# Hybrid attention, mLSTM, MLP and expert-lookup network over 256 tokens

A Trainium2 kernel in Tile, and a series of changes to it. Each change is traced through the code, then its result is given.

`Weights` streams [128, 2048] weight tiles from DRAM, splits them into high and low F32R parts, and each product is formed from three matmuls accumulated in PSUM (by `three` in `prod_t`). While `prod_t` and `prod_m` write these products, `tick` advances Python generators held in three `lanes`; the generators write the attention, mLSTM and helper instructions between the matmuls. A lane starts its next generator only when the one at its head is exhausted, so lanes 0 and 1 have at most one started generator each. Working tiles share few slots: two for `L`, four PSUM banks for `ac`, three for `raw`. Dependences between tiles and the wait for a free slot order the engines, inside `tc.manual_schedule()`.

## The inputs

The reference program's inputs, by name, type and shape:

~~~text
x: float32 [1, 256, 1024]
norm_mix_g: float32 [2, 1024]
w_in: float32 [2, 1024, 6664]
conv_w: float32 [2, 4, 1024]
conv_b: float32 [2, 1024]
b_igate: float32 [2, 4]
b_fgate: float32 [2, 4]
mlstm_norm_g: float32 [2, 1024]
attn_sinks: float32 [2, 16]
rel_bias: float32 [32, 16]
w_branch_m: float32 [2, 1024, 1024]
w_branch_a: float32 [2, 1024, 1024]
w_out: float32 [2, 1024, 1024]
norm_mlp_g: float32 [2, 1024]
w_up: float32 [2, 1024, 4096]
w_down: float32 [2, 4096, 1024]
final_norm_g: float32 [1024]
norm1_g_2: float32 [1, 1024]
w_in_2: float32 [1, 1024, 5120]
w_out_moba_2: float32 [1, 512, 1024]
w_out_sb_2: float32 [1, 512, 1024]
w_mix_out_2: float32 [1, 1024, 1024]
norm2_g_2: float32 [1, 1024]
peer_w_q_2: float32 [1, 1024, 2048]
peer_sub_keys_2: float32 [1, 8, 2, 128, 128]
peer_u_2: float32 [1, 16384, 1024]
peer_v_2: float32 [1, 16384, 1024]
final_norm_g_2: float32 [1024]
~~~

## The kernel

This version passes the check below. Parts that the changes do not touch are left out, as marked.

~~~python
import math
from collections import deque
import numpy as np
import concourse.bass as bass
import concourse.tile as tile
from concourse import mybir
F32 = mybir.dt.float32
F32R = mybir.dt.float32r
F16 = mybir.dt.float16
U32 = mybir.dt.uint32
AF = mybir.ActivationFunctionType
OP = mybir.AluOpType
PSUM = bass.MemoryType.PSUM
D = 1024
T = 256
KT = 8
EPS = 1e-6
NEG = -1e30
BW = 15
PR = (1.25, 1.65, 1.6, 1.5)
PZ = 2
GI = 3
LOOK, LAG, HI, LO, RAW = 4, 1, 6, 5, 3
FIRST, PIECE = 4, 512
NC = 32
NS, NA, NX, NB = 52, 60, 84, 96
KB = 0.61
GS = 2.0 ** 15
PK_G = 0
PK_CW = 56
PK_CB = PK_CW + 64
PK_BG = PK_CB + 16
PK_SK = PK_BG + 4
PK_WG = PK_SK + 32
PK_N = PK_WG + 320
C_ID = 0
C_IO = 128
C_TRI = 256
C_CM = 384
C_ZM = 640
C_OH = 1024
C_ON = 1408
C_N = 1792
Q_HEADS = [(j, 4 + j) if j < 4 else (4 + j, 8 + j) for j in range(8)]
# ... lines 45 to 95 left out
def lay_out(inp):
# ... lines 97 to 101 left out
    def tk(w, j):
        k = w.shape[0] // 128
        n = 16 // k
        b = w[:, j * n * 128:(j + 1) * n * 128].reshape(k, 128, n, 128)
        return b.transpose(1, 2, 0, 3).reshape(128, 2048)
    def mk(w, c0, nc, k0):
        nk = 2048 // nc
        b = w[k0 * 128:(k0 + nk) * 128, c0:c0 + nc].reshape(nk, 128, nc)
        return b.transpose(1, 0, 2).reshape(128, 2048)
    order = plan()
    wst = np.empty((len(order), 128, 2048), np.float32)
    waq = [f["w_in"][l][:, offs["aq"] + aqcols] for l in range(2)]
    wba = [f["w_branch_a"][l][aqcols] for l in range(2)]
# ... lines 115 to 152 left out
    def colv(a):
        return a.reshape(-1, 128).T
# ... lines 155 to 202 left out
class Weights:
    def __init__(self, nc, pool, wst, order):
        self.nc, self.pool, self.wst, self.order = nc, pool, wst, order
        self.raw, self.his, self.halves = {}, {}, {}
        self.loaded = self.split = self.done = self.used = 0
    def load(self):
        if self.loaded < len(self.order):
            t = self.pool.tile([128, 2048], F32, name="raw", tag="raw", bufs=RAW)
            n = 1024 if self.loaded < FIRST else 2048
            for o in range(0, 2048, n):
                self.nc.sync.dma_start(t[:, o:o + n], self.wst[self.loaded][:, o:o + n])
            self.raw[self.loaded] = t
            self.loaded += 1
    def load_first(self, between):
        t = self.pool.tile([128, 2048], F32, name="raw", tag="raw", bufs=RAW)
        self.nc.sync.dma_start(t[:, :1024], self.wst[0][:, :1024])
        between()
        self.nc.sync.dma_start(t[:, 1024:], self.wst[0][:, 1024:])
        self.raw[0] = t
        self.loaded = 1
    def pieces(self, i):
        n = 1024 if i >= FIRST else PIECE
        return [slice(j, j + n) for j in range(0, 1024, n)]
    def first(self):
        p, h = divmod(self.split, 2)
        while self.loaded <= p:
            self.load()
        hi = self.pool.tile([128, 1024], F32R, name="whi", tag="whi", bufs=HI)
        for s in self.pieces(self.split):
            self.nc.scalar.copy(hi[:, s], self.raw[p][:, h * 1024:(h + 1) * 1024][:, s])
        self.his[self.split] = hi
        self.split += 1
    def second(self):
        p, h = divmod(self.done, 2)
        hi = self.his.pop(self.done)
        lo = self.pool.tile([128, 1024], F32R, name="wlo", tag="wlo", bufs=LO)
        for s in self.pieces(self.done):
            self.nc.vector.tensor_sub(lo[:, s], self.raw[p][:, h * 1024:(h + 1) * 1024][:, s], hi[:, s].bitcast(F32))
        self.halves[self.done] = (hi, lo)
        self.done += 1
        if h == 1:
            del self.raw[p]
            self.load()
    def pump(self, upto):
        n = 2 * len(self.order)
        while self.split < min(upto, n) or self.done < min(upto - LAG, n):
            if self.split < min(upto, n) and self.split <= self.done + LAG:
                self.first()
            else:
                self.second()
    def get(self, nm):
        assert self.order[self.used // 2][0] == nm, (self.order[self.used // 2], nm)
        self.pump(self.used + 1 + LOOK)
        r = self.halves.pop(self.used)
        self.used += 1
        return r
    def get_all(self, nm, n):
        self.pump(self.used + 2 + LOOK)
        r = [self.halves.pop(self.used + i) for i in range(n)]
        self.used += n
        assert self.order[(self.used - 1) // 2][0] == nm
        return r
def body(tc, wst, xt, pk_d, cst_d, alibi_d, mg_d, fg_d, sk_d, rb_d, out):
    nc = tc.nc
    with tc.tile_pool(name="main", bufs=1) as sp, tc.tile_pool(name="wk", bufs=1) as wk, \
            tc.tile_pool(name="ws", bufs=1) as wp, tc.tile_pool(name="ps", bufs=1, space=PSUM) as ps, \
            tc.tile_pool(name="dr", bufs=1, space=bass.MemoryType.DRAM) as dr, tc.manual_schedule():
        pools = {}
        def slot(tag, dt=F32, n=2048):
            return pools["at"].tile([128, n], dt, name=tag, tag=tag)
        ws = Weights(nc, wp, wst, plan())
        mm, act, dve = nc.tensor.matmul, nc.scalar.activation, nc.vector
        def bank(tag, n):
            return ps.tile([128, 512], F32, name=tag, tag=tag, bufs=n)
        def mmb():
            return bank("mm", 3)
        def acb():
            return bank("ac", 4)
        def sdb():
            return bank("sd", 1)
        def v3(t, a, b, off=0):
            return t[:, off:off + a * b].rearrange("p (a b) -> p a b", a=a)
        def cat(o, n):
            return pools["cst"][:, o - 256:o - 256 + n]
        def r8(tag):
            return v3(slot(tag, F32R), 8, T)
        XR = sp.tile([128, NB - NX, T], F32, name="X")
        X = XR[:, :8]
        nc.scalar.preload_act_table_set("exp_and_others")
        ws.load_first(lambda: [nc.sync.dma_start(X[:, 2 * j:2 * j + 2], v3(xt, 2, T, off=512 * j)) for j in range(4)])
        pk = wk.tile([128, PK_N], F32, name="pk")
        nc.scalar.dma_start(pk[:, :PK_CW], pk_d[:, :PK_CW])
        cst = wk.tile([128, 256], F32, name="cst")
        ws.load()
        ws.load()
        nc.sync.dma_start(pk[:, PK_CW:], pk_d[:, PK_CW:])
        nc.sync.dma_start(cst, cst_d[:, :256])
        ident = cst[:, C_ID:C_ID + 128]
        iota = cst[:, C_IO:C_IO + 128]
        ones = wk.tile([128, 256], F32, name="ones")
        dve.memset(ones, 1.0)
        warm = sdb()
        for _ in range(5):
            mm(warm[:, :T], ones[:, :128], ones, start=True, stop=True)
        mhalf = wk.tile([128, 2], F32, name="mhalf")
        dve.memset(mhalf, -0.5)
        lanes = [deque(), deque(), deque()]
        clock = [0, 0.0, 1.0, 0.0, 1.0]
        pending = []
        def advance(lane):
            while lane:
                try:
                    next(lane[0])
                    return
                except StopIteration:
                    lane.popleft()
        def tick():
            clock[1] += clock[2]
            while clock[1] >= 1:
                clock[1] -= 1
                clock[0] ^= 1
                advance(lanes[clock[0]])
            clock[3] += clock[4]
            while clock[3] >= 1:
                clock[3] -= 1
                advance(lanes[2])
        def weave(gens, budget):
            gens, left = deque(gens), budget
            while gens:
                g = gens.popleft()
                try:
                    left -= next(g)
                except StopIteration:
                    continue
                gens.append(g)
                if left <= 0:
                    left += budget
                    yield
        def table_act(t, func):
            act(t, t, func)
            clock[1] -= PZ
        def idle(n):
            for _ in range(n):
                yield
        def start(gens, rate):
            clock[2] = rate
            for i, g in enumerate(gens):
                lanes[i % 2].append(g)
            return gens
        def finish(gens):
            while any(g.gi_frame is not None for g in gens):
                for lane in lanes:
                    advance(lane)
        def drain(which=(0, 1, 2)):
            while any(lanes[i] for i in which):
                for i in which:
                    advance(lanes[i])
        def flush(n=99):
            while pending and n:
                pending.pop(0)()
                n -= 1
        def three(out_ap, hi, lo, ah, al, first, last):
            mm(out_ap, hi, ah, start=first, stop=False, skip_group_check=True)
            mm(out_ap, hi, al, start=False, stop=False, skip_group_check=True)
            mm(out_ap, lo, ah, start=False, stop=last, skip_group_check=True)
        def prod_t(nm, act_parts, done, n, nk=KT, outer=(), k2=False, mid=None, keep=False, more=False):
            if k2:
                ah, al = [{k: t[:, k // 2, k % 2] for k in range(nk)} for t in act_parts]
            else:
                ah, al = [{k: t[:, k] for k in range(nk)} for t in act_parts]
            def step(p, b, w, k, o):
                s = slice(o * 128, o * 128 + 128)
                three(p[:, b * T:b * T + T], w[0][:, s], w[1][:, s], ah[k], al[k], k == 0 and b == 0, k == nk - 1)
            def first(k):
                if k % 2:
                    flush(1)
            for j in range(n):
                p = acb() if (mid or more) and j > 1 - more else mmb()
                if nk == KT and j in outer:
                    w = ws.get_all(nm, 2)
                    for k in range(nk):
                        for b in range(2):
                            step(p, b, w[b], k, k)
                        first(k)
                        if k % 2 and k < 7:
                            tick()
                elif nk == KT:
                    for b in range(2):
                        w = ws.get(nm)
                        for k in range(nk):
                            step(p, b, w, k, k)
                            first(k)
                            if k == 3 or (k == 7 and b == 0):
                                tick()
                else:
                    w = ws.get(nm)
                    for b in range(2):
                        for k in range(nk):
                            step(p, b, w, k, b * nk + k)
                            first(k)
                        if b == 0:
                            tick()
                if j == 0 and mid:
                    nop = [lambda: None]
                    pending.extend(nop * mid[2] + [mid[0]] + nop * mid[3] + [mid[1]])
                pending.append(lambda j=j, p=p: done(j, p))
                tick()
            if not keep:
                flush()
        def prod_m(nm, act_parts, done, n, nc_):
            ah, al = act_parts
            kh = 1024 // nc_
            for j in range(n):
                p = [mmb(), mmb()]
                for h in range(KT // kh):
                    hi, lo = ws.get(nm)
                    for t in range(2):
                        o = p[t][:, :nc_]
                        for kk in range(kh):
                            k = h * kh + kk
                            s = slice(kk * nc_, (kk + 1) * nc_)
                            a, b = ah[:, k, t * 128:t * 128 + 128], al[:, k, t * 128:t * 128 + 128]
                            mm(o, a, hi[:, s], start=k == 0, stop=False)
                            mm(o, a, lo[:, s], start=False, stop=False)
                            mm(o, b, hi[:, s], start=False, stop=k == KT - 1)
                        if h == 0 and t == 0:
                            flush()
                        if h < KT // kh - 1 or t == 0:
                            tick()
                pending.append(lambda j=j, p=p: done(j, p))
                tick()
            flush()
        def parts(hi, lo, src):
            nc.scalar.copy(hi, src)
            dve.tensor_sub(lo, src, hi.bitcast(F32))
        def b2(t):
            return t[:, None, :].to_broadcast([128, 2, T])
        H = [sp.tile([128, 8, T], F32R, name=n) for n in ("Hh", "Hl")]
        acc = XR[:, 8:10].rearrange("p a b -> p (a b)")
        Rb, Rb8 = XR[:, 10], XR[:, 11]
        rt = wk.tile([128, 2], F32, name="rt")
        gff = wk.tile([128, 8], F32, name="gff")
        def exp_ln():
            nc.scalar.preload_act_table_set("natural_log_exp_and_others")
        def gain(i):
            return pk[:, PK_G + 8 * i:PK_G + 8 * i + 8]
        def sum_sq(a, g=None):
            sq = None
            for j in range(4):
                new = wk.tile([128, 512], F32, name="sq", bufs=2) if j else a
                if g is None:
                    act(v3(new, 2, T), X[:, 2 * j:2 * j + 2], AF.Square)
                else:
# ... lines 456 to 465 left out
        def norm_pair(j, g):
            for k in (2 * j, 2 * j + 1):
                act(H[0][:, k], X[:, k], AF.Identity, scale=g[:, k:k + 1])
            for k in (2 * j, 2 * j + 1):
                dve.scalar_tensor_tensor(H[1][:, k], X[:, k], g[:, k:k + 1], H[0][:, k].bitcast(F32),
                                         op0=OP.mult, op1=OP.subtract)
# ... lines 472 to 483 left out
        def token_sums(*accs):
            p = sdb()
            for i, a in enumerate(accs):
                for t in range(2):
                    mm(p[:, 2 * i + t:2 * i + t + 1], a[:, t * 128:t * 128 + 128], ones[:, :1], start=True, stop=True,
                       skip_group_check=True)
            return p
        def over_tokens(p, o, r):
            for t in range(2):
                mm(p[:, o + t * 128:o + t * 128 + 128], r[:, t:t + 1].to_broadcast([128, 128]), ident, start=True,
                   stop=True, skip_group_check=True)
        def rsqrt(a):
            nc.gpsimd.tensor_tensor(a, a, mhalf[:, :a.shape[1]], op=OP.pow)
        def rsqrt_mean(out, sums, n=D):
            dve.tensor_scalar(out, sums, 1.0 / n, EPS, op0=OP.mult, op1=OP.add)
            rsqrt(out)
        def mean_a():
            finish(sums)
            rsqrt_mean(rt, token_sums(acc)[:, :2])
        def mean_b():
            p = sdb()
            over_tokens(p, 0, rt)
            dve.tensor_copy(Rb, p[:, :T])
            act(Rb8, p[:, :T], AF.Copy, scale=0.125)
        mean_r = (mean_a, mean_b, 6, 3)
        mean_0 = (mean_a, mean_b, 9, 4)
        def mean_r2(acc2):
            r1 = wk.tile([128, 4], F32, name="r1")
# ... lines 512 to 519 left out
            def b():
# ... lines 521 to 525 left out
                r1b = pools["at"].tile([128, T], F32, name="r1b", tag="junk")
                dve.tensor_copy(r1b, p[:, T:])
                def rest():
                    for k in range(KT):
                        dve.scalar_tensor_tensor(X[:, k], X[:, k], gain(6)[:, k:k + 1], r1b, op0=OP.mult, op1=OP.mult)
                        if k % 2:
                            yield
                lanes[2].append(rest())
            return a, b, 11, 5
        BT = []
        def bias_load():
            BT.extend(v3(slot(f"BT{i}"), 8, T) for i in range(2))
            rb = wk.tile([32, 16], F32, name="rb")
            nc.sync.dma_start(rb, rb_d)
            oh, row = [pools["at"].tile([128, 768], F32, name="oh", tag="L", bufs=2) for _ in range(2)]
            nc.sync.dma_start(oh, cst_d[:, C_OH:])
            return rb, oh, row[:16, :384]
        def bias_table(rb, oh, row):
# ... lines 544 to 548 left out
            d = dr.tile([16, n, 384], F32, name="toep")
            nc.gpsimd.dma_start(d, row[:, None, :].to_broadcast([16, n, 384]))
            for i in range(2):
                for a in range(0, 128, n):
                    src = bass.AP(tensor=d.tensor, offset=d.offset + 8 * i * n * 384 + 127 - a,
                                  ap=[[383, n], [n * 384, 8], [1, 256]])
                    nc.gpsimd.dma_start(BT[i][a:a + n], src)
            yield
        OW = ((0, 128), (128, 256))
        def scores(j, Q, K, kblk, stick):
            p = [acb(), acb()]
            rows = [slice(64 * e, 64 * e + 64) for e in range(2)]
            if stick:
                for e, r in enumerate(rows):
                    mm(p[e][:, :T], K[r, kblk, :128], Q[r, j], start=True, stop=True)
                for e, r in enumerate(rows):
                    mm(p[e][:, T:384], K[r, kblk, 128:], Q[r, j, 128:], start=True, stop=True, skip_group_check=True)
            else:
                for e, r in enumerate(rows):
                    mm(p[e][:, :128], Q[r, j, :128], K[r, kblk, :128], start=True, stop=True)
                for e, r in enumerate(rows):
                    mm(p[e][:, 128:384], Q[r, j, 128:], K[r, kblk], start=True, stop=True, skip_group_check=True)
            return p
        def values(j, P, V, vcol, Y):
            p = acb()
            rows = [slice(64 * e, 64 * e + 64) for e in range(2)]
            cols = [slice(vcol + 64 * e, vcol + 64 * e + 64) for e in range(2)]
            for e in range(2):
                mm(p[rows[e], :T], V[:, 0, cols[e]], P[:, e, :T], start=True, stop=False, skip_group_check=True)
            for e in range(2):
                mm(p[rows[e], 128:T], V[:, 1, cols[e]], P[:, e, T:], start=False, stop=True, skip_group_check=True)
            yield
            nc.scalar.copy(Y[0][:, j], p[:, :T])
            yield
            dve.tensor_sub(Y[1][:, j], p[:, :T], Y[0][:, j].bitcast(F32))
            yield
        def soft_pair(j, Q, K, V, kblk, bias, sink, Y):
            at = pools["at"]
            sm = at.tile([128, 5, 2, 2], F32, name="sm", bufs=2)
            p = scores(j, Q, K, kblk, False)
            yield
            L = at.tile([128, 2, 384], F32, name="L", bufs=2)
            for e in range(2):
                for b, (o, w) in enumerate(OW):
                    dve.tensor_tensor_reduce(L[:, e, o:o + w], p[e][:, o:o + w], bias(e)[:, 256 - w:], 1.0,
                                             NEG if sink is None else sink[:, e:e + 1], op0=OP.add, op1=OP.max,
                                             accum_out=sm[:, 0, e, b:b + 1])
            dve.tensor_scalar_mul(sm[:, 1], sm[:, 0], -1.0)
            yield
            for e in range(2):
                for b, (o, w) in enumerate(OW):
                    act(L[:, e, o:o + w], L[:, e, o:o + w], AF.Exp, bias=sm[:, 1, e, b:b + 1],
                        accum_out=sm[:, 2, e, b:b + 1])
                if sink is not None:
                    act(sm[:, 3, e], sm[:, 1, e], AF.Exp, bias=sink[:, e:e + 1])
                yield
            if sink is not None:
                dve.tensor_add(sm[:, 2], sm[:, 2], sm[:, 3])
            dve.reciprocal(sm[:, 4], sm[:, 2])
            for b, (o, w) in enumerate(OW):
                l = L[:, :, o:o + w]
                dve.tensor_tensor(l, l, sm[:, 4, :, b:b + 1].to_broadcast([128, 2, w]), op=OP.mult)
            yield
            p = [acb(), acb()]
            for e in range(2):
                for i in range(3):
                    nc.tensor.transpose(p[e][:, i * 128:i * 128 + 128], L[:, e, i * 128:i * 128 + 128], ident)
            yield
            for e in range(2):
                nc.scalar.copy(L[:, e], p[e][:, :384])
            yield
            yield from values(j, L, V, 128 * kblk, Y)
        def stick_pair(j, Q, K, V, s, sums, Y):
            p = scores(j, Q, K, j, True)
            yield
            z = pools["at"].tile([128, 2, 384], F32, name="L", bufs=2)
            for e in range(2):
                dve.tensor_tensor(z[:, e], p[e][:, :384], cat(C_ZM, 384), op=OP.add)
            dve.scalar_tensor_tensor(s, z, -1.0, z, op0=OP.mult, op1=OP.min)
            yield
            act(s, s, AF.Exp)
            act(s, s, AF.Ln, bias=1.0)
            yield
            dve.scalar_tensor_tensor(s, z, 0.0, s, op0=OP.max, op1=OP.add)
            yield
            tri, one, hl = sums
            nc.scalar.copy(hl[:, 0], s)
            yield
            dve.tensor_sub(hl[:, 1], s, hl[:, 0].bitcast(F32))
            yield
            pa, pb = [acb()[:, :2 * n].rearrange("p (e t) -> p e t", e=2) for n in (T, 128)]
            for i in range(2):
                mm(pa, tri, hl[:, i, :, :T], start=i == 0, stop=False, skip_group_check=True)
            for i in range(2):
                mm(pa[:, :, 128:], one, hl[:, i, :, T:], start=False, stop=i == 1, skip_group_check=True)
            for i in range(2):
                mm(pb, tri, hl[:, i, :, T:], start=i == 0, stop=i == 1, skip_group_check=True)
            yield
            dve.tensor_tensor(z[:, :, :T], z[:, :, :T], pa, op=OP.subtract)
            dve.tensor_tensor(z[:, :, T:], z[:, :, T:], pb, op=OP.subtract)
            yield
            act(z, z, AF.Exp)
            yield
            yield from values(j, z, V, 128 * j, Y)
        def mixer(l):
            CV, MQt, MV, MOt = slot("CV", n=8 * 259), slot("MQ"), slot("MV", n=8 * 257), slot("MO")
            MQ, MO = v3(MQt, 8, T), v3(MOt, 2, 1024)
            AQ, KV = v3(slot("AQ"), 8, T), slot("KV")
            GBt = slot("GB")
            GB = v3(GBt, 8, T)
            HA = (r8("HA"), r8("HB"))
            AK, AV = v3(KV, 2, T), v3(KV, 2, 256, off=512)
# ... lines 661 to 665 left out
            wg = [pools["at"].tile([128, 160], F32R, name=n, tag="hm", bufs=2) for n in ("wgh", "wgl")]
            def ev_scaled(dst, r):
                def f(j, p):
                    dve.tensor_tensor(dst[:, 2 * j:2 * j + 2], v3(p, 2, T), b2(r), op=OP.mult)
                return f
            if l == 0:
                lanes[2].append(bias_table(*bias))
            prod_t("aq", H, ev_scaled(AQ, Rb8), 4, outer=(0,) if l else (), mid=mean_r if l else mean_0)
            parts(wg[0], wg[1], pk[:, PK_WG + 160 * l:PK_WG + 160 * l + 160])
            prod_t("ak", H, ev_scaled(AK, Rb), 1)
            def ev_av(j, p):
                for t in range(2):
                    act(AV[:, t], p[t][:, :256], AF.Copy, scale=rt[:, t:t + 1])
            prod_m("av", H, ev_av, 1, 256)
            G = acc[:4].rearrange("p (a b) -> p a b", a=2)
# ... lines 681 to 689 left out
            acol = wk.tile([128, 2, 4], F32, name="acol")
            expm = wk.tile([128, 2, 4], F32, name="expm")
            nM = pools["at"].tile([4, T], F32, name="nM")
            nMd = dr.tile([4, T], F32, name="nMd", bufs=2)
            def gates():
                ig, F = G[:, 0], G[:, 1]
                ww = pools["at"].tile([128, 2, T], F32, name="ww", tag="hm", bufs=2)
# ... lines 697 to 716 left out
                for t in range(2):
                    s = slice(t * 128, t * 128 + 128)
                    nc.tensor.transpose(p[:, 4 * t:4 * t + 4], ig[:, s], ident[:4, :4])
                    nc.tensor.transpose(p[:, 8 + 4 * t:12 + 4 * t], w2[:, s], ident[:4, :4])
                dve.tensor_copy(acol, v3(p, 2, 4))
                act(expm, v3(p, 2, 4, off=8), AF.Exp)
                dve.scalar_tensor_tensor(expm, expm, EPS, expm, op0=OP.mult, op1=OP.mult)
                yield
            c = PK_SK + 16 * l
            exp_ln()
            swa = start([soft_pair(j, AQ, AK, AV, j // 4, lambda e, j=j: BT[j // 4][:, 2 * (j % 4) + e],
                                   pk[:, c + 2 * j:c + 2 * j + 2], HA) for j in range(8)], PR[0])
            dve.memset(CVx[:, :, :3], 0.0)
            def ev_mqk(j, p):
                dve.tensor_tensor(CVx[:, 2 * j:2 * j + 2, 3:], v3(p, 2, T), b2(Rb), op=OP.mult)
            def conv():
                for c in range(8):
                    w = pk[:, PK_CW + 32 * l + 4 * c:PK_CW + 32 * l + 4 * c + 4]
                    bcol = pk[:, PK_CB + 8 * l + c:PK_CB + 8 * l + c + 1]
                    act(MQ[:, c], CVx[:, c, 0:T], AF.Identity, scale=w[:, 0:1], bias=bcol)
# ... lines 737 to 744 left out
                yield
            lanes[2].append(gates())
            prod_t("mqk", H, ev_mqk, 4)
            lanes[2].append(conv())
            dve.memset(MV4[:, :, :, 256:257], 1.0)
            def ev_mv(j, p):
                for t in range(2):
                    act(MV4[:, t, 2 * j:2 * j + 2, :256], v3(p[t], 2, 256), AF.Copy, scale=rt[:, t:t + 1])
            prod_m("mv", H, ev_mv, 2, 512)
            def ev_mo(j, p):
                for t in range(2):
                    act(MO[:, t, 512 * j:512 * j + 512], p[t], AF.Copy, scale=rt[:, t:t + 1])
            prod_m("mo", H, ev_mo, 2, 512)
            table_act(MOt, AF.Sigmoid)
            exp_ln()
            HM = []
            def gated():
                for t in range(2):
                    dve.tensor_mul(MO[:, t], MO[:, t], mgb)
                    yield
                nc.gpsimd.dma_start(mgb, bass.AP(tensor=nMd.tensor, offset=nMd.offset, ap=[[0, 128], [1, 4 * T]]))
                yield from idle(GI)
                HM.extend(slot(tag, F32R).rearrange("p (h e t) -> p h e t", h=4, e=2) for tag in ("CV", "AQ"))
                start([mlstm(h) for h in range(4)], PR[3])
                yield
            def mlstm(h):
                kq, nm = acb(), mgb[:, h * T:h * T + T]
                q, k = MQ[:, h], MQ[:, 4 + h]
                mm(kq[:, :T], k[:, :128], q, start=True, stop=True)
                mm(kq[:, T:384], k[:, 128:], q[:, 128:], start=True, stop=True, skip_group_check=True)
                yield
                W = pools["at"].tile([128, 2, 384], F32, name="L", bufs=2)[:, 0]
                cm = cat(C_CM, T)
                dve.scalar_tensor_tensor(W[:, :T], nm, acol[:, 0, h:h + 1], cm, op0=OP.add, op1=OP.add)
                dve.scalar_tensor_tensor(W[:, T:384], nm[:, 128:T], acol[:, 1, h:h + 1], cm[:, :128],
                                         op0=OP.add, op1=OP.add)
                yield
                act(W, W, AF.Exp)
                yield
                dve.scalar_tensor_tensor(W, kq[:, :384], 128 ** -0.5, W, op0=OP.mult, op1=OP.mult)
                yield
                N = [acb(), acb()]
                mm(N[0][:, :257], W[:, :128], MV4[:, 0, h], start=True, stop=True)
                mm(N[1][:, :257], W[:, 128:T], MV4[:, 0, h], start=True, stop=False)
                mm(N[1][:, :257], W[:, T:384], MV4[:, 1, h], start=False, stop=True)
                yield
                sm = wk.tile([128, 3, 2], F32, name="sm", bufs=3)
                junk = pools["at"].tile([128, 256], F32, name="junk")
                for t in range(2):
                    act(junk, N[t][:, :256], AF.Square, accum_out=sm[:, 0, t:t + 1])
                    act(sm[:, 1, t:t + 1], N[t][:, 256:257], AF.Square, scale=EPS ** 0.5)
                yield
                dve.tensor_tensor(sm[:, 1], sm[:, 1], expm[:, :, h], op=OP.max)
                dve.scalar_tensor_tensor(sm[:, 2], sm[:, 0], 1.0 / 256, sm[:, 1], op0=OP.mult, op1=OP.add)
                rsqrt(sm[:, 2])
                yield
                hm = pools["at"].tile([128, 2, 256], F32, name="hm", bufs=2)
                for t in range(2):
                    dve.scalar_tensor_tensor(hm[:, t], N[t][:, :256], sm[:, 2, t:t + 1],
                                             MO[:, t, 256 * h:256 * h + 256], op0=OP.mult, op1=OP.mult)
                yield
                p = acb()
                for c in range(2):
                    for t in range(2):
                        nc.tensor.transpose(p[:, c * T + t * 128:c * T + t * 128 + 128],
                                            hm[:, t, c * 128:c * 128 + 128], ident)
                yield
                nc.scalar.copy(HM[0][:, h], v3(p, 2, T))
                yield
                dve.tensor_sub(HM[1][:, h], v3(p, 2, T), HM[0][:, h].bitcast(F32))
                yield
            lanes[2].append(gated())
            prod_t("gb", H, ev_scaled(GB, Rb), 4)
            table_act(GBt, AF.Sigmoid)
            def ev_ba(j, p):
                s = slice(2 * j, 2 * j + 2)
                dve.tensor_tensor(GB[:, s], v3(p, 2, T), GB[:, s], op=OP.mult)
            finish(swa)
            prod_t("ba", HA, ev_ba, 4)
            GAt = slot("HA")
            GA = v3(GAt, 8, T)
# ... lines 826 to 828 left out
            Y = (r8("HB"), r8("KV"))
            prod_t("bm", HM, merge(GA, GB, Y), 4, k2=True)
            residual("wo", Y, gain(2 * l + 1))
        def merge(GA, GB, Y):
            def f(j, p):
                s = slice(2 * j, 2 * j + 2)
                dve.tensor_tensor(GA[:, s], v3(p, 2, T), GA[:, s], op=OP.mult)
                dve.tensor_add(GA[:, s], GA[:, s], GB[:, s])
                parts(Y[0][:, s], Y[1][:, s], GA[:, s])
            return f
        def residual(nm, Y, g):
            def ev(j, p):
                dve.tensor_add(X[:, 2 * j:2 * j + 2], v3(p, 2, T), X[:, 2 * j:2 * j + 2])
                norm_pair(j, g)
            prod_t(nm, Y, ev, 4, outer=(0,))
            norm_sums()
        def mlp(g, g2=None, acc2=None):
            U = (v3(slot("CV", F32R), 4, 512), v3(slot("MQ", F32R), 4, 512))
            RL = slot("MV")
            banks = [acb() for _ in range(4)]
            def ev_up(j, p):
                rl = RL[:, 512 * (j % 4):512 * (j % 4) + 512]
                sq = wk.tile([128, 512], F32, name="sq", bufs=2)
                dve.scalar_tensor_tensor(v3(rl, 2, T), v3(p, 2, T), 0.0, b2(Rb), op0=OP.max, op1=OP.mult)
                act(sq, rl, AF.Square)
                parts(U[0][:, j % 4], U[1][:, j % 4], sq)
            def down(kt, w, bs):
                hi, lo = w
                i, o = (kt // 2) % 4, (kt % 2) * T
                for b in bs:
                    if b == 1:
                        flush()
                    for c in (2 * b, 2 * b + 1):
                        s = slice(c * 128, c * 128 + 128)
                        three(banks[b][:, (c % 2) * T:(c % 2) * T + T], hi[:, s], lo[:, s],
                              U[0][:, i, o:o + T], U[1][:, i, o:o + T], kt == 0 and c % 2 == 0, kt == 31)
            for j in range(16):
                prod_t("up", H, lambda _, p, j=j: ev_up(j, p), 1, outer=() if j else (0,), mid=None if j else mean_r,
                       keep=True)
                if j > 1:
# ... lines 869 to 873 left out
            for b in range(4):
# ... lines 875 to 877 left out
                norm_pair(b, g)
            norm_sums(*([(acc2, g2)] if acc2 is not None else []))
        def mixer2(acc2):
            ALI = v3(slot("BT0"), 8, T)
            nc.gpsimd.dma_start(ALI, alibi_d.rearrange("p (a b) -> p a b", a=8))
            qk = [slot("MV"), slot("MO")]
            QA, KA, QB, KB = [v3(qk[i // 2], 4, T, off=1024 * (i % 2)) for i in range(4)]
            vv = slot("KV")
            VA, VB = v3(vv, 2, 512), v3(vv, 2, 512, off=1024)
            GAt, GBt = slot("HA"), slot("GB")
            GA, GB = v3(GAt, 8, T), v3(GBt, 8, T)
            ya, yb = slot("AQ", F32R), slot("HB", F32R)
            YA = (v3(ya, 4, T), v3(ya, 4, T, off=1024))
            YB = (v3(yb, 4, T), v3(yb, 4, T, off=1024))
            def ev(dst, r):
                def f(j, p):
                    dve.tensor_tensor(dst[:, 2 * j:2 * j + 2], v3(p, 2, T), b2(r), op=OP.mult)
                return f
            def ev_v(dst):
                def f(j, p):
                    for t in range(2):
                        act(dst[:, t], p[t], AF.Copy, scale=rt[:, t:t + 1])
                return f
            prod_t("qa", H, ev(QA, Rb8), 2, outer=(0,), mid=mean_r2(acc2), keep=True)
            prod_t("ka", H, ev(KA, Rb), 2, more=True)
            prod_m("va", H, ev_v(VA), 1, 512)
            exp_ln()
            moba = start([soft_pair(j, QA, KA, VA, j, lambda e, j=j: ALI[:, 2 * j + e], None, YA)
                          for j in range(4)], PR[1])
            prod_t("qb", H, ev(QB, Rb8), 2)
            prod_t("kb", H, ev(KB, Rb), 2)
            prod_m("vb", H, ev_v(VB), 1, 512)
            SS = slot("BT1")
            sr = [slot(n, F32R) for n in ("CV", "MQ")]
            tri, one = sr[0][:, :128], sr[1][:, :128]
            nc.scalar.copy(tri, cat(C_TRI, 128))
            nc.scalar.copy(one, ones[:, :128])
            hl = [t[:, 128:1664].rearrange("p (i e t) -> p i e t", i=2, e=2) for t in sr]
            stick = start([stick_pair(j, QB, KB, VB, v3(SS, 2, 384, off=1024 * (j % 2)), (tri, one, hl[j % 2]), YB)
                           for j in range(4)], PR[2])
            prod_t("g2a", H, ev(GA, Rb), 4)
            prod_t("g2b", H, ev(GB, Rb), 4)
            table_act(GAt, AF.Sigmoid)
            table_act(GBt, AF.Sigmoid)
            def ev_om(j, p):
                s = slice(2 * j, 2 * j + 2)
                dve.tensor_tensor(GA[:, s], v3(p, 2, T), GA[:, s], op=OP.mult)
            finish(moba)
            prod_t("om", YA, ev_om, 4, nk=4)
            finish(stick)
            Y = (r8("CV"), r8("MQ"))
            prod_t("os", YB, merge(GB, GA, Y), 4, nk=4)
            residual("mix", Y, gain(5))
        def peer():
            Af = pools["pr"].tile([128, NX * T], F32, name="A")
            A = v3(Af, NX, T)
            H2 = H
            def part(col, n):
                return Af[:, col:col + n]
            def blocks(i, n):
                i %= NB
                return A[:, i:i + n] if i < NX else XR[:, i - NX:i - NX + n]
            o = NS * T
            SK = v3(part(o, 2048), 16, 128)
# ... lines 942 to 949 left out
            SC = v3(part(o - 4096, 4096), 32, 128)
            i1T, i2T = [pools["pr"].tile([128, T], F16, name=n) for n in ("i1T", "i2T")]
            gT = pools["pr"].tile([128, T], F32, name="gT")
            gp = pools["pr"].tile([128, 2, T], F16, name="gp")
            io8 = pools["pr"].tile([128, 128, 8], F16, name="io8")
            dve.tensor_copy(io8, iota[:, :, None].to_broadcast([128, 128, 8]))
            def normed():
                for k in range(KT):
                    dve.scalar_tensor_tensor(A[:, k], X[:, k], gain(5)[:, k:k + 1], Rb, op0=OP.mult, op1=OP.mult)
                    if k % 2:
                        yield
# ... lines 961 to 971 left out
            def ev_q(j, p):
                nc.scalar.copy(qs[j % 3], p)
                pending[:0] = [lambda: None, lambda: score(j)]
            def score(j):
                q = qs[j % 3]
                p = acb()
                for b in range(2):
                    for t in range(2):
                        o = (2 * b + t) * 128
                        mm(p[:, o:o + 128], q[:, b * T + t * 128:b * T + t * 128 + 128], SK[:, 2 * j + b],
                           start=True, stop=True, skip_group_check=True)
                nc.scalar.copy(SC[:, 4 * j:4 * j + 4], v3(p, 4, 128))
                if j == 3:
                    lanes[0].append(normed())
                lanes[2].append(weave([top16(st[:, t, 2 * j + b], it[:, t, 2 * j + b], SC[:, 4 * j + 2 * b + t])
                                       for b in range(2) for t in range(2)], KB))
                if j == 7:
                    lanes[2].append(weave([route(t) for t in range(2)], KB))
                    lanes[2].append(gate_parts())
            def route(t):
                r = NS * T + 3072 + 2432 * t
                CAND = v3(part(r, 8 * 136), 8, 136)
# ... lines 994 to 1028 left out
                mx = wk.tile([128, 8], F32, name="mx", bufs=2)
# ... lines 1030 to 1063 left out
            def gate_parts():
                dve.tensor_scalar_mul(gT, gT, GS)
                dve.tensor_copy(gp[:, 0], gT)
                dve.tensor_sub(gp[:, 1], gT, gp[:, 0])
                yield
            def gate_blocks(i0, n, psum):
# ... lines 1070 to 1074 left out
                def one_hot(out, src, c0, c, t0, m):
                    dve.tensor_tensor(out, io8[:, c0:c0 + c, :m], src[:, None, t0:t0 + m].to_broadcast([128, c, m]),
                                      op=OP.is_equal)
                def scale(t0, m, p):
                    g = p[:, :m * w].rearrange("p (t i) -> p i t", t=m)
                    if both:
                        gs = pools["pr"].tile([128, 36, 8], F32, name="gs")[:, :n, :m]
# ... lines 1082 to 1096 left out
                for t0 in range(0, T, step):
                    m = min(step, T - t0)
                    o2 = pools["pr"].tile([128, 128, 8], F16, name="o2", bufs=2)
                    e1 = pools["pr"].tile([128, NA, 8], F16, name="e1")[:, :n, :m]
                    o1 = pools["pr"].tile([128, 2, NA, 8], F16, name="o1", bufs=2)
# ... lines 1102 to 1116 left out
            xs = dr.tile([128, 8 * T], F32, name="xs")
# ... lines 1118 to 1121 left out
            def ev_u(i):
                def f(_, p):
                    act(blocks(i, 2), v3(p, 2, T), AF.Gelu)
                return f
            def us(a, b):
                for i in range(a, b, 2):
                    prod_t("u", H2, ev_u(i), 1, outer=() if i else (0,), keep=True)
# ... lines 1129 to 1135 left out
            def split_w(j):
                w = (wk.tile([128, 2, T], F32R, name="wvh", tag="sq", bufs=2),
                     pools["pr"].tile([128, 2, T], F32R, name="wvl", bufs=2))
                parts(w[0], w[1], blocks(2 * j, 2))
                return w
            def v_step(i, b, w, hl, first, last):
                t, n = divmod(i, 2)
                a, c = w[0][:, b, t * 128:t * 128 + 128], w[1][:, b, t * 128:t * 128 + 128]
                hi, lo = [x[:, 512 * n:512 * n + 512] for x in hl]
                mm(banks[i], a, hi, start=first, stop=False)
                mm(banks[i], a, lo, start=False, stop=False)
                mm(banks[i], c, hi, start=False, stop=last)
# ... lines 1148 to 1172 left out
            XT = v3(part(12288, 2048), 2, D)
            XG = v3(part(14336, 2048), 2, D)
            gtb = part(16384, D)
            junk = part(17408, 512)
            fs = wk.tile([128, 2, 4], F32, name="fs")
# ... lines 1178 to 1223 left out
        with tc.tile_pool(name="at", bufs=1) as pools["at"]:
# ... lines 1225 to 1235 left out
            pools["cst"] = pools["at"].tile([128, C_OH - 256], F32, name="catt")
# ... lines 1237 to 1243 left out
        with tc.tile_pool(name="pr", bufs=1) as pools["pr"]:
            peer()
_OUTS = [((1, T, D), "float32")]
def kernel(**inputs):
# ... lines 1248 to 1251 left out
    for name, a in lay_out(inputs).items():
        arrays[f"in_{name}_dram"] = a
        args.append(nc.dram_tensor(f"in_{name}_dram", a.shape, mybir.dt.from_np(a.dtype), kind="ExternalInput").ap())
    for i, (shape, dtype) in enumerate(_OUTS):
        dt = mybir.dt.from_np(np.dtype(dtype))
        args.append(nc.dram_tensor(f"out_{i}_dram", shape, dt, kind="ExternalOutput").ap())
# ... lines 1258 to 1262 left out
~~~

## The check

Each version is built for the chip and then run in the instruction-level simulator with its race detector on. The run must end, and the outputs must be finite and agree with the reference within bounds. A version can fail by a data race (a PSUM bank conflict among them), a semaphore race, a deadlock, NaN or inf, wrong values, a read of memory that it has not written, or a refusal by the build. The simulator fills memory that was never written with NaN and refuses most reads of bytes that still belong to an earlier tile. Tile gives a tile its slot at its first write; tiles of one tag take their slots in the order in which the code first writes them, while other ready work may be reordered; a deadlock over slots is found when the kernel is built.

## Change 1, to the kernel above

~~~diff
--- before.py
+++ after.py
@@ -24,6 +24,7 @@
 FIRST, PIECE = 4, 512
 NC = 32
 NS, NA, NX, NB = 52, 60, 84, 96
+TILES = "tiles"
 KB = 0.61
 GS = 2.0 ** 15
 PK_G = 0
@@ -321,7 +322,7 @@
             while clock[1] >= 1:
                 clock[1] -= 1
                 clock[0] ^= 1
-                advance(lanes[clock[0]])
+                advance(lanes[clock[0]] or lanes[1 - clock[0]])
             clock[3] += clock[4]
             while clock[3] >= 1:
                 clock[3] -= 1
@@ -349,6 +350,23 @@
             for i, g in enumerate(gens):
                 lanes[i % 2].append(g)
             return gens
+        def together(a, b):
+            left, tiled = [a, b], True
+            while left:
+                for g in list(left):
+                    try:
+                        r = next(g)
+                    except StopIteration:
+                        left.remove(g)
+                        continue
+                    if not tiled or g is left[-1]:
+                        yield
+                tiled = bool(left) and r is TILES
+        def start_pairs(gens, rate):
+            clock[2] = rate
+            twos = [together(gens[i], gens[i + 1]) for i in range(0, len(gens), 2)]
+            lanes[0].extend(twos)
+            return twos
         def finish(gens):
             while any(g.gi_frame is not None for g in gens):
                 for lane in lanes:
@@ -616,7 +634,7 @@
             yield
             for e in range(2):
                 nc.scalar.copy(L[:, e], p[e][:, :384])
-            yield
+            yield TILES
             yield from values(j, L, V, 128 * kblk, Y)
         def stick_pair(j, Q, K, V, s, sums, Y):
             p = scores(j, Q, K, j, True)
@@ -648,7 +666,7 @@
             dve.tensor_tensor(z[:, :, T:], z[:, :, T:], pb, op=OP.subtract)
             yield
             act(z, z, AF.Exp)
-            yield
+            yield TILES
             yield from values(j, z, V, 128 * j, Y)
         def mixer(l):
             CV, MQt, MV, MOt = slot("CV", n=8 * 259), slot("MQ"), slot("MV", n=8 * 257), slot("MO")
@@ -724,7 +742,7 @@
                 yield
             c = PK_SK + 16 * l
             exp_ln()
-            swa = start([soft_pair(j, AQ, AK, AV, j // 4, lambda e, j=j: BT[j // 4][:, 2 * (j % 4) + e],
+            swa = start_pairs([soft_pair(j, AQ, AK, AV, j // 4, lambda e, j=j: BT[j // 4][:, 2 * (j % 4) + e],
                                    pk[:, c + 2 * j:c + 2 * j + 2], HA) for j in range(8)], PR[0])
             dve.memset(CVx[:, :, :3], 0.0)
             def ev_mqk(j, p):
@@ -765,7 +783,7 @@
                 nc.gpsimd.dma_start(mgb, bass.AP(tensor=nMd.tensor, offset=nMd.offset, ap=[[0, 128], [1, 4 * T]]))
                 yield from idle(GI)
                 HM.extend(slot(tag, F32R).rearrange("p (h e t) -> p h e t", h=4, e=2) for tag in ("CV", "AQ"))
-                start([mlstm(h) for h in range(4)], PR[3])
+                start_pairs([mlstm(h) for h in range(4)], PR[3])
                 yield
             def mlstm(h):
                 kq, nm = acb(), mgb[:, h * T:h * T + T]
@@ -902,7 +920,7 @@
             prod_t("ka", H, ev(KA, Rb), 2, more=True)
             prod_m("va", H, ev_v(VA), 1, 512)
             exp_ln()
-            moba = start([soft_pair(j, QA, KA, VA, j, lambda e, j=j: ALI[:, 2 * j + e], None, YA)
+            moba = start_pairs([soft_pair(j, QA, KA, VA, j, lambda e, j=j: ALI[:, 2 * j + e], None, YA)
                           for j in range(4)], PR[1])
             prod_t("qb", H, ev(QB, Rb8), 2)
             prod_t("kb", H, ev(KB, Rb), 2)
@@ -913,7 +931,7 @@
             nc.scalar.copy(tri, cat(C_TRI, 128))
             nc.scalar.copy(one, ones[:, :128])
             hl = [t[:, 128:1664].rearrange("p (i e t) -> p i e t", i=2, e=2) for t in sr]
-            stick = start([stick_pair(j, QB, KB, VB, v3(SS, 2, 384, off=1024 * (j % 2)), (tri, one, hl[j % 2]), YB)
+            stick = start_pairs([stick_pair(j, QB, KB, VB, v3(SS, 2, 384, off=1024 * (j % 2)), (tri, one, hl[j % 2]), YB)
                            for j in range(4)], PR[2])
             prod_t("g2a", H, ev(GA, Rb), 4)
             prod_t("g2b", H, ev(GB, Rb), 4)
~~~

The change adds `together` and `start_pairs`, which step attention and `mlstm` generators two at a time from `lanes[0]`, and lets `tick` fall back to the other lane. Two things are to be checked: whether the two `L` buffers and four `ac` banks always cover the generators in progress, and whether every `soft_pair` of `swa` has read `AQ` before `mlstm` writes `HM[1]` in that slot.

`start_pairs` appends every `together` to `lanes[0]`, and `lanes[1]` receives no attention or `mlstm` generator. `advance` leaves a `together` only when `left` is empty, so two inner generators are open, in the same round. Each writes one `L` tile, which makes two. In banks, `scores`, the transposes of `soft_pair`, `pa` with `pb`, and `N` take two per generator; `values`, `kq` and the transposes of `mlstm` take one. Each group is fully read in an earlier round than the next group's first write: `dve.scalar_tensor_tensor(W, kq[:, :384], ...` precedes `N`, for instance. So 2 × 2 = 4 banks cover the pair. The last reads of `L` and of the banks are all written before the pair ends, so the next pair waits only on earlier instructions.

`AQ` is read by `scores` through `Q[r, j...]`, in the first step of a `soft_pair`. `gated` appends the `mlstm` pairs to the same deque, behind the four `swa` pairs. All eight `scores` are therefore written before `dve.tensor_sub(HM[1][:, h], ...`, and the new tile's wait for the `AQ` slot depends on earlier instructions alone.

Verdict: it passes the check.

Result: the version passed the check.

## Change 2, to the kernel above

~~~diff
--- before.py
+++ after.py
@@ -24,6 +24,7 @@
 FIRST, PIECE = 4, 512
 NC = 32
 NS, NA, NX, NB = 52, 60, 84, 96
+TILES = "tiles"
 KB = 0.61
 GS = 2.0 ** 15
 PK_G = 0
@@ -321,7 +322,7 @@
             while clock[1] >= 1:
                 clock[1] -= 1
                 clock[0] ^= 1
-                advance(lanes[clock[0]])
+                advance(lanes[clock[0]] or lanes[1 - clock[0]])
             clock[3] += clock[4]
             while clock[3] >= 1:
                 clock[3] -= 1
@@ -616,7 +617,7 @@
             yield
             for e in range(2):
                 nc.scalar.copy(L[:, e], p[e][:, :384])
-            yield
+            yield TILES
             yield from values(j, L, V, 128 * kblk, Y)
         def stick_pair(j, Q, K, V, s, sums, Y):
             p = scores(j, Q, K, j, True)
@@ -648,7 +649,7 @@
             dve.tensor_tensor(z[:, :, T:], z[:, :, T:], pb, op=OP.subtract)
             yield
             act(z, z, AF.Exp)
-            yield
+            yield TILES
             yield from values(j, z, V, 128 * j, Y)
         def mixer(l):
             CV, MQt, MV, MOt = slot("CV", n=8 * 259), slot("MQ"), slot("MV", n=8 * 257), slot("MO")
~~~

The change lets `tick` advance the other of the first two lanes when the chosen one is empty, and makes `soft_pair` and `stick_pair` yield `TILES` at one point. Two things are to be checked: whether no consumer of these generators uses the yielded value as a number, and whether the new pacing keeps every read of `AQ` and `L` ahead of the next tile's first write in that slot.

`soft_pair` and `stick_pair` generators enter `lanes` through `start`. `advance` calls `next(lane[0])` and discards what it returns; `finish` and `drain` step generators only through `advance`. The one line that computes with a yielded value is `left -= next(g)` in `weave`, and `score` hands `weave` only `top16` and `route` generators. The string `TILES` therefore meets no arithmetic.

The fallback chooses which deque to advance and moves no generator between deques. Lanes 0 and 1 still have at most one started generator each, so two `L` tiles and 2 × 2 = 4 `ac` banks are the most that these generators hold. A successor in a lane writes its `L` after its predecessor's `values` matmuls are written.

For `AQ`, lane 0 holds four `soft_pair` generators and lane 1 the other four, ten steps each. While both deques are filled, `tick` alternates between them and `finish` advances each in turn, so neither leads by more than a few steps. `HM[1]` is written in the eleventh step of an `mlstm`, when the last `scores` of either lane is long written. The waits for the `AQ` and `L` slots thus look back at earlier instructions.

Verdict: it passes the check.

Result: the version passed the check.

## Change 3, to the kernel above

~~~diff
--- before.py
+++ after.py
@@ -300,10 +300,15 @@
         ident = cst[:, C_ID:C_ID + 128]
         iota = cst[:, C_IO:C_IO + 128]
         ones = wk.tile([128, 256], F32, name="ones")
+        acol, expm = [wk.tile([128, 2, 4], F32, name=n) for n in ("acol", "expm")]
         dve.memset(ones, 1.0)
         warm = sdb()
-        for _ in range(5):
+        onesr = wk.tile([128, 512], F32R, name="onesr", tag="sq", bufs=2)[:, :128]
+        dve.memset(onesr.bitcast(F32), 1.0)
+        for _ in range(4):
             mm(warm[:, :T], ones[:, :128], ones, start=True, stop=True)
+        for n in (128, 128, 128, 64, 64, 64, 96, 96, 96):
+            mm(warm[:, :n], onesr, onesr[:, :n], start=True, stop=True)
         mhalf = wk.tile([128, 2], F32, name="mhalf")
         dve.memset(mhalf, -0.5)
         lanes = [deque(), deque(), deque()]
@@ -363,8 +368,8 @@
                 n -= 1
         def three(out_ap, hi, lo, ah, al, first, last):
             mm(out_ap, hi, ah, start=first, stop=False, skip_group_check=True)
-            mm(out_ap, hi, al, start=False, stop=False, skip_group_check=True)
-            mm(out_ap, lo, ah, start=False, stop=last, skip_group_check=True)
+            mm(out_ap, lo, ah, start=False, stop=False, skip_group_check=True)
+            mm(out_ap, hi, al, start=False, stop=last, skip_group_check=True)
         def prod_t(nm, act_parts, done, n, nk=KT, outer=(), k2=False, mid=None, keep=False, more=False):
             if k2:
                 ah, al = [{k: t[:, k // 2, k % 2] for k in range(nk)} for t in act_parts]
~~~

The change allocates `acol` and `expm` in `body`, adds warm-up matmuls on a new F32R tile `onesr` under tag `sq`, and swaps the last two matmuls of `three`. Two things are to be checked: whether `onesr`, written through `bitcast(F32)`, is a legal and fully written F32R operand, and whether the `acol` and `expm` that `gates` writes are those `mlstm` reads, with a slot free for them.

`onesr` is the first 128 columns of a [128, 512] F32R tile under tag `sq`. `dve.memset(onesr.bitcast(F32), 1.0)` writes those same columns with the same element size. The nine new matmuls read `onesr` and `onesr[:, :n]` with `n` at most 128, so no unwritten column is read, and both operands are F32R holding an exact 1.0. They write `warm`, which no printed line reads. They depend only on the memset and on the earlier warm-up matmuls, so the `sq` slot and the `sd` bank come free without waiting for later work.

The new `acol` and `expm` in `body` are never written, and a tile takes its slot at its first write, so they occupy none. `mixer` still binds its own `acol = wk.tile([128, 2, 4], F32, name="acol")` and `expm`; `gates` and `mlstm` are nested in `mixer` and share that pair.

In `three`, `start=first` stays on the first matmul and `stop=last` on the third. By the Trainium skill's PSUM page a matmul without `first_mm` adds where the written-bit is set, and the first of the three sets it, so the same three products still accumulate, in another order.

Verdict: it passes the check.

Result: the version passed the check.

## Change 4, on top of change 1

~~~diff
--- before.py
+++ after.py
@@ -363,10 +363,7 @@
                         yield
                 tiled = bool(left) and r is TILES
         def start_pairs(gens, rate):
-            clock[2] = rate
-            twos = [together(gens[i], gens[i + 1]) for i in range(0, len(gens), 2)]
-            lanes[0].extend(twos)
-            return twos
+            return start([together(gens[i], gens[i + 1]) for i in range(0, len(gens), 2)], rate)
         def finish(gens):
             while any(g.gi_frame is not None for g in gens):
                 for lane in lanes:
~~~

The change makes `start_pairs` hand its `together` generators to `start`, which places successive pairs on alternating lanes instead of all on `lanes[0]`. Two things are to be checked: whether the two `L` buffers and four `ac` banks suffice for every generator in progress on both lanes, and whether each half of `SS` and each `hl` entry serves only one unfinished `stick_pair` at a time.

`start` puts the pairs of `swa` on lanes 0 and 1 in turn, and `tick` alternates between them, so four `soft_pair` generators are open. Call one lane's a, b and the other's c, d. `tiled` begins as True, so a pair's first advance writes both `scores`; after that the order is a, c, b. Banks suffice: a's reduction frees two for c, c's frees two for d, and b and d hold four.

`L` has two slots. a's and c's `dve.tensor_tensor_reduce(L[:, e, o:o + w], ...` take both, and b's is the third first write. The same instruction needs a third `sm`, also two slots. An `L` slot comes free after a's or c's `values` matmuls, which need `dve.reciprocal(sm[:, 4], sm[:, 2])` and the scaling of `L`. Those are written behind b's reduction, and the Trainium skill's PSUM page calls the VectorE queue strict FIFO. b waits for a or c, and both wait behind b.

`stick` has a second fault: j = 0 and j = 2 are open together and share `SS` half 0 and `hl[0]`. The `swa` circle comes earlier in the code and already stops the build.

Verdict: it deadlocks.

Result: the version deadlocked.

~~~text
DeadlockException: Deadlock detected!
Tile raw_720 (needed by I-721, InstDMACopy from kernel.py::214) is waiting for a slot of tag 'raw' (without tag= or offset=, a tile's tag is its name) of pool 'ws' (bufs=3); all of that tag's slots are held by raw_452, raw_513, raw_609.
Tile L_708 (needed by I-709, InstCustomDveAnt from kernel.py::608) is waiting for a slot of tag 'L' (without tag= or offset=, a tile's tag is its name) of pool 'at' (bufs=2); all of that tag's slots are held by L_683, L_702.
Tile sm_630 (needed by I-709, InstCustomDveAnt from kernel.py::608) is waiting for a slot of tag 'sm' (without tag= or offset=, a tile's tag is its name) of pool 'at' (bufs=2); all of that tag's slots are held by sm_623, sm_651.
If the tiles on a line above must be live at the same time, raise bufs= for their tag or give some of them another tag.
[cut]
~~~
